# A change to a kernel

A Trainium2 kernel in Tile. Each change is traced through the code before it is run; then its result is given, and at the end why.

## The inputs

From the reference program:

~~~python
D_MODEL = 1024
BATCH = 1
SEQ = 1024
DEPTH = 1
D_MIX = D_MODEL
ATT_WIDTH = D_MIX // 2
SSD_WIDTH = D_MIX - ATT_WIDTH
HEAD_DIM = 64
N_Q_HEADS = ATT_WIDTH // HEAD_DIM
N_KV_HEADS = 2
Q_PER_KV = N_Q_HEADS // N_KV_HEADS
ROPE_AXIS_DIM = HEAD_DIM // 2
ROPE_THETA = 10000.0
Q_BLOCK = 128
GRID_W = 64
SSD_HEAD_DIM = 64
SSD_HEADS = SSD_WIDTH // SSD_HEAD_DIM
SSD_GROUPS = 2
HEADS_PER_GROUP = SSD_HEADS // SSD_GROUPS
D_STATE = 128
CONV_WIDTH = 5
CONV_CH = SSD_WIDTH + 2 * SSD_GROUPS * D_STATE
CHUNK = 128
N_DIRS = 2
D_FF = 2816
PLE_DIM = 256
N_NORMS = 4
ALPHA = (2.0 * DEPTH) ** 0.25
BETA = (8.0 * DEPTH) ** -0.25
SPLIT_SIZES = [N_Q_HEADS * HEAD_DIM, N_KV_HEADS * HEAD_DIM, N_KV_HEADS * HEAD_DIM,
               SSD_WIDTH, SSD_WIDTH, SSD_GROUPS * D_STATE, SSD_GROUPS * D_STATE,
               N_DIRS * SSD_HEADS]
IN_PROJ_WIDTH = sum(SPLIT_SIZES)
SPLIT_POINTS = [int(v) for v in np.cumsum(SPLIT_SIZES)[:-1]]
LN_EPS = 1e-5
RMS_EPS = 1e-6
~~~

The reference program's inputs, by name, type and shape:

~~~text
x: float32 [1, 1024, 1024]
p: float32 [1, 1, 1024, 256]
ln_g: float32 [1, 4, 1024]
ln_b: float32 [1, 4, 1024]
ffn1_w_in: float32 [1, 1024, 5632]
ffn1_w_out: float32 [1, 2816, 1024]
w_in: float32 [1, 1024, 2320]
q_norm: float32 [1, 64]
k_norm: float32 [1, 64]
conv_w: float32 [1, 5, 1024]
conv_b: float32 [1, 1024]
dt_bias: float32 [1, 2, 8]
a_log: float32 [1, 2, 8]
d_skip: float32 [1, 8]
ssd_norm: float32 [1, 512]
w_out: float32 [1, 1024, 1024]
ffn2_w_in: float32 [1, 1024, 5632]
ffn2_w_out: float32 [1, 2816, 1024]
ple_w: float32 [1, 256, 1024]
ple_gate_w: float32 [1, 1024, 1024]
ple_gate_b: float32 [1, 1024]
~~~

## The kernel

This version passes the check below. Parts that the changes do not touch are left out, as marked.

~~~python
import math
from contextlib import ExitStack, contextmanager
import numpy as np
import concourse.bass as bass
import concourse.tile as tile
from concourse import mybir
F32 = mybir.dt.float32
F32R = mybir.dt.float32r
BF16 = mybir.dt.bfloat16
AF = mybir.ActivationFunctionType
ALU = mybir.AluOpType
AX = mybir.AxisListType
PSUM = bass.MemoryType.PSUM
DRAM = bass.MemoryType.DRAM
P = 128
S = 1024
D = 1024
NT = S // P
KD = D // P
DFF = 2816
NF = DFF // P
GRP = 2
HD = 64
NQ = 8
NKV = 2
SSDH = 8
ALPHA = 2.0 ** 0.25
LN_EPS = 1e-5
RMS_EPS = 1e-6
NEG = -1e30
class Layer:
    def __init__(self, ctx, tc, I, out):
        self.ctx, self.tc, self.nc, self.I, self.out = ctx, tc, tc.nc, I, out
        self.const = ctx.enter_context(tc.tile_pool(name="const", bufs=1))
        self.big = ctx.enter_context(tc.tile_pool(name="big", bufs=2, space=PSUM))
        self.sm = ctx.enter_context(tc.tile_pool(name="sm", bufs=4, space=PSUM))
        self.dram = ctx.enter_context(tc.tile_pool(name="dram", bufs=1, space=DRAM))
        self.small = ctx.enter_context(tc.tile_pool(name="small", bufs=4))
        self.xp = ctx.enter_context(tc.tile_pool(name="xp", bufs=1))
        nc = self.nc
        self.ident = self.const.tile([P, P], F32, name="ident")
        nc.sync.dma_start(out=self.ident, in_=I["ident"])
        self.mhalf = self.const.tile([P, 16], F32, name="mhalf")
        nc.gpsimd.memset(self.mhalf, -0.5)
        self.pend = []
    def psb(self):
        return self.big.tile([P, 1024], F32, name="big")
    def pss(self):
        return self.sm.tile([P, 512], F32, name="sm")
    @contextmanager
    def in_order(self, *engines):
        cur = self.nc.cur_bb
        traced = cur.bb.instructions
        last = traced[-1]
        yield
        assert self.nc.cur_bb is cur
        start = next(k for k in reversed(range(len(traced))) if traced[k] is last) + 1
        dep = mybir.DependencyInfo(mybir.DependencyClass.NoSync, mybir.DependencyReason.DATA)
        before = {}
        for i in traced[start:]:
            if i.engine in engines:
                if i.engine in before:
                    self.tc.add_manual_dep(i, before[i.engine].name, dep, reason="in_order")
                before[i.engine] = i
    def lo(self, out, full, hi):
        self.nc.vector.tensor_tensor(out=out, in0=full, in1=hi.bitcast(F32), op=ALU.subtract)
    def open_ring(self, ctx, n):
        self.ring = ctx.enter_context(self.tc.tile_pool(name="ring", bufs=n, side="right"))
    def open_raw(self, ctx, n):
        self.rp = ctx.enter_context(self.tc.tile_pool(name="rawp", bufs=n, side="right"))
    def raw(self, src, n=1024):
        r = self.rp.tile([P, 1024], F32, name="raw")
        self.nc.sync.dma_start(out=r[:, :n], in_=src)
        return r
    def split(self, src, n=512, pool=None):
        b = (pool or self.ring).tile([P, 2, 512], F32R, name="blk")
        self.nc.scalar.copy(out=b[:, 0, :n], in_=src)
        self.lo(b[:, 1, :n], src, b[:, 0, :n])
        return b
    def wload(self, src, pool=None):
        r = self.raw(src)
        return [self.split(r[:, i * 512:(i + 1) * 512], pool=pool) for i in range(2)]
    def mm3(self, ps, pairs):
        n = 3 * len(pairs)
        i = 0
        for (ah, al), (bh, bl) in pairs:
            for a, b in ((ah, bl), (al, bh), (ah, bh)):
                self.nc.tensor.matmul(ps, lhsT=a, rhs=b, start=(i == 0), stop=(i == n - 1))
                i += 1
    def newton(self, r, v, n):
        V = self.nc.vector
        t = self.small.tile([P, 16], F32, name="rs_t")[:, :n]
        V.tensor_tensor(out=t, in0=r, in1=r, op=ALU.mult)
        V.tensor_tensor(out=t, in0=t, in1=v, op=ALU.mult)
        V.tensor_scalar(out=t, in0=t, scalar1=-0.5, scalar2=1.5, op0=ALU.mult, op1=ALU.add)
        V.tensor_tensor(out=r, in0=r, in1=t, op=ALU.mult)
    def rsqrt(self, out, v, n):
        self.nc.gpsimd.tensor_tensor(out=out, in0=v, in1=self.mhalf[:, :n], op=ALU.pow)
        self.newton(out, v, n)
    def new_xT(self):
        return [[self.xp.tile([P, KD, 512], F32R, name=f"x{'hl'[j]}{h}") for j in range(2)] for h in range(2)]
    def load_ln(self, ctx, i, pool=None):
        nc = self.nc
        pool = pool or ctx.enter_context(self.tc.tile_pool(name=f"lnp{i}", bufs=1))
        g = pool.tile([P, D], F32, name="ln_g")
        b = pool.tile([P, D], F32, name="ln_b")
        nc.sync.dma_start(out=g, in_=self.I["ln_g"][i:i + 1, :].broadcast_to([P, D]))
        nc.sync.dma_start(out=b, in_=self.I["ln_b"][i:i + 1, :].broadcast_to([P, D]))
        return g, b
    def ln_stats(self, a):
        nc = self.nc
        st = self.small.tile([P, 2, 6], F32, name="ln_st")
        for i in range(2):
            nc.vector.bn_stats(st[:, i], a[:, i * 512:(i + 1) * 512])
        mv = self.small.tile([P, 2], F32, name="ln_mv")
        nc.vector.bn_aggr(mv, st)
        v = self.small.tile([P, 1], F32, name="ln_v")
        nc.vector.tensor_scalar(out=v, in0=mv[:, 1:2], scalar1=LN_EPS / ALPHA ** 2, scalar2=None, op0=ALU.add)
        r = self.small.tile([P, 1], F32, name="ln_r")
        nc.gpsimd.tensor_tensor(out=r, in0=v, in1=self.mhalf[:, :1], op=ALU.pow)
        return a, mv, v, r
    def ln_apply(self, a, mv, v, r, gb):
        nc = self.nc
        self.newton(r, v, 1)
        nb = self.small.tile([P, 1], F32, name="ln_nb")
        nc.vector.scalar_tensor_tensor(out=nb, in0=mv[:, 0:1], scalar=-1.0, in1=r, op0=ALU.mult, op1=ALU.mult)
        nc.scalar.activation(out=a, in_=a, func=AF.Identity, bias=nb, scale=r)
        nc.vector.tensor_tensor(out=a, in0=a, in1=gb[0], op=ALU.mult)
        nc.gpsimd.tensor_tensor(out=a, in0=a, in1=gb[1], op=ALU.add)
    def ln_last(self, a, mv, v, r, gb, out):
        nc = self.nc
        self.newton(r, v, 1)
        nb = self.small.tile([P, 1], F32, name="ln_nb")
# ... lines 134 to 143 left out
    def to_xT(self, a, xT, t):
        nc = self.nc
        ps = self.psb().rearrange("p (k t) -> p k t", t=P)
        for k in range(KD):
            nc.tensor.transpose(out=ps[:, k], in_=a[:, k * P:(k + 1) * P], identity=self.ident)
        h, c = t // 4, (t % 4) * P
        hi = xT[h][0][:, :, c:c + P]
        nc.scalar.copy(out=hi, in_=ps)
        self.lo(xT[h][1][:, :, c:c + P], ps, hi)
    def pop(self, n=1):
        for _ in range(n):
            if self.pend:
                self.pend.pop(0)()
    def new_xS(self, ctx):
        pool = ctx.enter_context(self.tc.tile_pool(name="xE", bufs=1))
        x = self.new_xT()
        e = [[pool.tile([P, 4, 512], F32R, name=f"xE{i}{'hl'[j]}") for j in range(2)] for i in range(3)]
        lo, hi = slice(0, 4), slice(4, 8)
        X = {"B11": [v[:, lo] for v in x[0]], "B21": [v[:, hi] for v in x[0]],
             "T1": [v[:, lo] for v in x[1]], "B22": [v[:, hi] for v in x[1]]}
        for i in range(3):
            X[f"T{i + 2}"] = [v[:, :] for v in e[i]]
        return x, X
    def put(self, X, name, k, c, src):
        hi, lo = X[name]
        self.nc.scalar.copy(out=hi[:, k, c], in_=src)
        self.lo(lo[:, k, c], src, hi[:, k, c])
    def xS_sums(self, X, k, c, b12, b22, b11, b21, tmp):
        V, G = self.nc.vector, self.nc.gpsimd
        t1, t2, t3 = (tmp.tile(list(b12.shape), F32, name=f"xt{i}") for i in range(3))
        V.tensor_tensor(out=t3, in0=b22, in1=b12, op=ALU.subtract)
# ... lines 175 to 179 left out
        V.tensor_tensor(out=t2, in0=b22, in1=t1, op=ALU.subtract)
# ... lines 181 to 186 left out
    def to_xS(self, a, x, X, t, tmp):
# ... lines 188 to 191 left out
        for k in range(KD):
            nc.tensor.transpose(out=ps[:, k], in_=a[:, k * P:(k + 1) * P], identity=self.ident)
        c = slice((t % 4) * P, (t % 4 + 1) * P)
        k = slice(0, 4)
        b12 = tmp.tile([P, 4, P], F32, name="xb12")
# ... lines 197 to 199 left out
    def product(self, w, x):
        ps = self.pss()
        wv = w.rearrange("p l (k c) -> p l k c", c=P)
        self.mm3(ps, [((wv[:, 0, k], wv[:, 1, k]), (x[0][:, k], x[1][:, k])) for k in range(4)])
        return ps
    def ffn_h(self, X, wi, tmp, hD):
        nc = self.nc
        V, G, A = nc.vector, nc.gpsimd, nc.scalar
        def half(name):
            return tmp.tile([P, 512], F32, name=name)
        def first(f):
            g, u = self.raw(wi[f, 0]), self.raw(wi[f, 1])
            a11, a12, a21, a22 = g[:, :512], g[:, 512:], u[:, :512], u[:, 512:]
            p1 = half("p1")
            A.copy(out=p1, in_=self.product(self.split(a11), X["B11"]))
            sg = tmp.tile([P, S], F32, name="sg")
            V.tensor_tensor(out=sg[:, :512], in0=p1, in1=self.product(self.split(a12), X["B21"]), op=ALU.add)
            return a11, a12, a21, a22, p1, sg
# ... lines 218 to 243 left out
    def ffn_out(self, t, hs, ws, acc):
        ps = self.psb()
        c = slice((t % 4) * P, (t % 4 + 1) * P)
        for n in range(2):
            self.mm3(ps[:, n * 512:(n + 1) * 512], [((h[t // 4][:, 0, c], h[t // 4][:, 1, c]), (w[n][:, 0], w[n][:, 1])) for h, w in zip(hs, ws)])
        self.nc.vector.scalar_tensor_tensor(out=acc[t], in0=ps, scalar=0.5 / ALPHA, in1=acc[t], op0=ALU.mult, op1=ALU.add)
    def ffn_y(self, hD, wo, acc, lnp, other, after=None, mid=None):
# ... lines 251 to 279 left out
                        def apply(t=t, stats=stats):
                            self.ln_apply(*stats, lnp)
                            if after:
                                after(t)
# ... lines 284 to 287 left out
    def ple(self, tmp):
        nc, I = self.nc, self.I
        self.eD = self.dram.tile([NT, P, D], F32, name="eD")
        pT = [self.wload(I["pT"][:, k]) for k in range(2)]
        we = [self.wload(I["we"][n]) for n in range(2)]
        for t in range(NT):
# ... lines 294 to 297 left out
            e = tmp.tile([P, D], F32, name="sg")
            nc.scalar.copy(out=e, in_=ps)
            nc.sync.dma_start(out=self.eD[t], in_=e)
    def in_proj(self, c, xT):
        nc, tc, I = self.nc, self.tc, self.I
        vpool = c.enter_context(tc.tile_pool(name="qkv", bufs=1))
        V = vpool.tile([P, NT, NKV, 2, HD], F32R, name="V")
        pool = c.enter_context(tc.tile_pool(name="qk", bufs=1))
        K = pool.tile([P, NKV, 2, S], F32R, name="K")
        Q = pool.tile([P, NQ, S], F32R, name="Q")
        self.qkv = (Q, K, V)
        const = self.const
        self.dt = const.tile([P, NT, 16], F32, name="dt")
        with ExitStack() as c2:
            self.qkv_part(c2, xT)
        with ExitStack() as c2:
            self.xn_pool, wk = (c2.enter_context(tc.tile_pool(name=n, bufs=2)) for n in ("xturn", "xwork"))
            prep = self.ssd_prep(c2.enter_context(tc.tile_pool(name="prep", bufs=1)))
            self.xbc_part(c2, wk, xT, prep)
    def bcast(self, pool, name, key, n):
        t = pool.tile([P, n], F32, name=name)
        self.nc.sync.dma_start(out=t, in_=self.I[key].broadcast_to([P, n]))
        return t
    def kv_weights(self, part):
        if part == 0:
            self.wkv = []
        for k in ((0,), (3, 6))[part]:
            n = min(3, KD - k)
            r = self.raw(self.I["wkv"][:, k * 272:(k + n) * 272], n * 272)
            self.wkv += [self.split(r[:, i * 272:(i + 1) * 272], 272) for i in range(n)]
    def kv(self, t, xT):
        h, cc = t // 4, slice((t % 4) * P, (t % 4 + 1) * P)
        ps = self.pss()
        prs = []
        for k in range(KD):
            w = self.wkv[k][:, :, :272]
            prs.append(((xT[h][0][:, k, cc], xT[h][1][:, k, cc]), (w[:, 0], w[:, 1])))
        self.mm3(ps[:, :272], prs)
        return ps
    def q_weights(self):
        self.wq = [b for i in range(4) for b in self.wload(self.I["wq"][i])]
    def qq(self, t, xT):
        h, cc = t // 4, slice((t % 4) * P, (t % 4 + 1) * P)
        ps = self.pss()
        prs = []
        for k in range(KD):
            w = self.wq[k]
            prs.append(((xT[h][0][:, k, cc], xT[h][1][:, k, cc]), (w[:, 0], w[:, 1])))
        self.mm3(ps, prs)
        return ps
    def qkv_part(self, c, xT):
        nc, tc, I = self.nc, self.tc, self.I
        Q, K, V = self.qkv
        tabs = c.enter_context(tc.tile_pool(name="tabs", bufs=1))
        wk = c.enter_context(tc.tile_pool(name="qwork", bufs=2))
        cs = tabs.tile([P, NT, HD], F32, name="cs")
        sn = tabs.tile([P, NT, HD], F32, name="sn")
        nc.sync.dma_start(out=cs, in_=I["cs"])
        nc.sync.dma_start(out=sn, in_=I["sn"])
        dtb = self.bcast(tabs, "dtb", "dt_bias", 16)
        T = {}
        def tables(nm, scale):
            w = self.bcast(tabs, f"w_{nm}", f"{nm}n", HD)
            ws = self.bcast(tabs, f"ws_{nm}", f"{nm}ns", HD)
            T1 = tabs.tile([P, NT, HD], F32, name="T1")
            T2 = tabs.tile([P, NT, HD], F32, name="T2")
            for t_, a, b in ((T1, cs, w), (T2, sn, ws)):
                nc.vector.scalar_tensor_tensor(out=t_, in0=a, scalar=scale, in1=b.unsqueeze(1).broadcast_to([P, NT, HD]), op0=ALU.mult, op1=ALU.mult)
            T[nm] = (T1, T2)
        def norm(ps, nh):
            v = ps.rearrange("p (h d) -> p h d", d=HD)
            sq = wk.tile([P, nh, HD], F32, name="sq")
            nc.scalar.activation(out=sq, in_=v, func=AF.Square)
            ss = self.small.tile([P, 16], F32, name="ss")[:, :nh]
            nc.vector.reduce_sum(ss, sq, axis=AX.X)
            nc.vector.tensor_scalar(out=ss, in0=ss, scalar1=1.0 / HD, scalar2=RMS_EPS, op0=ALU.mult, op1=ALU.add)
            r = self.small.tile([P, 16], F32, name="qr")[:, :nh]
            nc.gpsimd.tensor_tensor(out=r, in0=ss, in1=self.mhalf[:, :nh], op=ALU.pow)
            return v, nh, sq, ss, r
        def rope(v, nh, m, ss, r, nm, t):
            self.newton(r, ss, nh)
            qn = wk.tile([P, nh, HD], F32, name="qn")
            nc.vector.tensor_tensor(out=qn, in0=v, in1=r.unsqueeze(2).broadcast_to([P, nh, HD]), op=ALU.mult)
            T1, T2 = (x[:, t] for x in T[nm])
            H2 = HD // 2
            for a in range(2):
                o = slice(a * H2, (a + 1) * H2)
                i = slice((1 - a) * H2, (2 - a) * H2)
                nc.vector.tensor_tensor(out=m[:, :, o], in0=qn[:, :, i], in1=T2[:, o].unsqueeze(1).broadcast_to([P, nh, H2]), op=ALU.mult)
            nc.vector.tensor_tensor(out=qn, in0=qn, in1=T1.unsqueeze(1).broadcast_to([P, nh, HD]), op=ALU.mult)
            nc.vector.tensor_tensor(out=qn, in0=qn, in1=m, op=ALU.add)
            return qn
        NK = NKV * HD
        late = []
        def kv_front(t, ps):
            nc.vector.tensor_tensor(out=self.dt[:, t], in0=ps[:, 256:272], in1=dtb, op=ALU.add)
            vv = ps[:, NK:2 * NK].rearrange("p (g d) -> p g d", d=HD)
            st = norm(ps[:, :NK], NKV)
            nc.scalar.copy(out=V[:, t, :, 0], in_=vv)
            self.lo(V[:, t, :, 1], vv, V[:, t, :, 0])
            return st
        def kv_back(t, st):
            kn = rope(*st, "k", t).unsqueeze(2).broadcast_to([P, NKV, 2, HD])
            kd = wk.tile([P, NKV, 2, 2, HD], F32R, name="qs", bufs=3)
            nc.scalar.copy(out=kd[:, :, 0], in_=kn)
            def turn():
                pt = self.pss().rearrange("p (g j t) -> p g j t", g=NKV, j=2)
                for g in range(NKV):
                    for j in range(2):
                        nc.tensor.transpose(out=pt[:, g, j], in_=kd[:, g, j].rearrange("p a d -> p (a d)").bitcast(F32), identity=self.ident)
                nc.scalar.copy(out=K[:, :, :, t * P:(t + 1) * P], in_=pt)
            late.append(turn)
            return kd[:, :, 1], kn, kd[:, :, 0]
        def q_front(t, ps):
            return norm(ps, NQ)
        def q_back(t, st):
            qs = wk.tile([P, NQ, 2, HD], F32R, name="qs", bufs=3)
            qn = rope(*st, "q", t)
            nc.scalar.copy(out=qs[:, :, 0], in_=qn)
            def turn():
                pt = self.psb().rearrange("p (h t) -> p h t", t=P)
                qv = qs.bitcast(F32)
                for hh in range(NQ):
                    nc.tensor.transpose(out=pt[:, hh], in_=qv[:, hh].rearrange("p a d -> p (a d)"), identity=self.ident)
                nc.scalar.copy(out=Q[:, :, t * P:(t + 1) * P], in_=pt)
            late.append(turn)
            return qs[:, :, 1], qn, qs[:, :, 0]
        backs, los = [], []
        def step(t, ps, front, back):
            if len(late) > 1 or not front:
                late.pop(0)()
            st = front(t, ps) if front else None
            if los:
                self.lo(*los.pop())
            if backs:
                los.append(backs.pop()())
            if front:
                backs.append(lambda: back(t, st))
        tables("q", HD ** -0.5)
        for t in range(NT):
            ps = self.qq(t, xT)
# ... lines 439 to 447 left out
        self.x0 = self.xbc_gemm(0, xT, 1)
        assert not late and not backs and not los
    def xbc_weights(self, j):
        return [b.rearrange("p l (k c) -> p l k c", c=P) for b in self.wload(self.I["wx"][j])]
    def xbc_half(self, w, xT, h, ps):
        self.mm3(ps, [((w[k // 4][:, 0, k % 4], w[k // 4][:, 1, k % 4]), (xT[h][0][:, k], xT[h][1][:, k])) for k in range(KD)])
    def xbc_gemm(self, j, xT, n):
        w = self.xbc_weights(j)
        ps = self.psb()
        for h in range(2):
            self.xbc_half(w, xT, h, ps[:, h * 512:(h + 1) * 512])
            if h or n == 1:
                self.pop(2)
        return ps
    def xbc_part(self, c, wk, xT, prep):
        nc, tc, I = self.nc, self.tc, self.I
        tabs = c.enter_context(tc.tile_pool(name="xtab", bufs=1))
        cw = tabs.tile([P, 8, 6], F32, name="cw")
        nc.sync.dma_start(out=cw, in_=I["cw"])
        self.xbn = self.dram.tile([NT, P, 768], F32, name="xbn")
        self.bcT = self.dram.tile([P, 4, S], F32, name="bcT")
        def conv(j, a, ps, c, n, o0, o1, first):
            if first:
                m = slice(max(c, o0), min(c + n, o1))
                nc.scalar.activation(out=a[:, m], in_=ps[:, m.start - c:m.stop - c], func=AF.Identity, bias=cw[:, j, 5:6], scale=cw[:, j, 2:3])
            for tap in (0, 1, 3, 4):
                d = tap - 2
                o = slice(max(o0, c - d), min(o1, c + n - d))
                if o.start < o.stop:
                    nc.vector.scalar_tensor_tensor(out=a[:, o], in0=ps[:, o.start + d - c:o.stop + d - c], scalar=cw[:, j, tap:tap + 1], in1=a[:, o], op0=ALU.mult, op1=ALU.add)
        for j in range(8):
            a = wk.tile([P, S], F32, name="conv")
# ... lines 480 to 499 left out
            if j < 6:
                xn = self.xn_pool.tile([P, NT, P], F32, name="xn_t")
                def turn(half, a=a, xn=xn, j=j):
                    pt = self.pss().rearrange("p (c t) -> p c t", t=P)
                    for q in range(4):
                        cc = half * 4 + q
                        nc.tensor.transpose(out=pt[:, q], in_=a[:, cc * P:(cc + 1) * P], identity=self.ident)
                    nc.scalar.copy(out=xn[:, half * 4:half * 4 + 4], in_=pt)
                    if half:
                        nc.sync.dma_start(out=self.xbn[:, :, j * P:(j + 1) * P].rearrange("c t d -> t c d"), in_=xn)
                self.pend += [lambda t=turn: t(0), lambda t=turn: t(1)]
    def z_weights(self, pool):
        self.wz = [b for i in range(4) for b in self.wload(self.I["wz"][i], pool)]
    def z_part(self, c, xT, between):
        nc, tc = self.nc, self.tc
        wk = c.enter_context(tc.tile_pool(name="zwork", bufs=2))
        self.zd = self.dram.tile([NT, P, 512], F32, name="zd")
        for t in range(NT):
# ... lines 518 to 527 left out
            z = wk.tile([P, 512], F32, name="z")
            nc.scalar.activation(out=z, in_=ps, func=AF.Silu)
            nc.sync.dma_start(out=self.zd[t], in_=z)
    def ssd_prep(self, wk):
        nc, tc, I = self.nc, self.tc, self.I
        V = nc.vector
        N16 = NT * 16
        def tmp(nm, dt=F32):
            return wk.tile([P, N16], dt, name=nm)
        x = self.dt.rearrange("p c j -> p (c j)")
        m, u, den, z, z2, p = (tmp(n) for n in ("pm", "pu", "pden", "pz", "pz2", "pp"))
        V.tensor_scalar(out=m, in0=x, scalar1=-1.0, scalar2=None, op0=ALU.mult)
        V.tensor_tensor(out=u, in0=m, in1=x, op=ALU.max)
        nc.scalar.activation(out=u, in_=u, func=AF.Exp, scale=-1.0)
        V.tensor_scalar(out=den, in0=u, scalar1=2.0, scalar2=None, op0=ALU.add)
        V.reciprocal(den, den)
        V.tensor_tensor(out=z, in0=u, in1=den, op=ALU.mult)
        V.tensor_tensor(out=z2, in0=z, in1=z, op=ALU.mult)
        V.tensor_scalar(out=p, in0=z2, scalar1=1.0 / 19, scalar2=None, op0=ALU.mult)
        for d in (17, 15, 13, 11, 9, 7, 5, 3):
            V.scalar_tensor_tensor(out=p, in0=p, scalar=1.0 / d, in1=z2, op0=ALU.add, op1=ALU.mult)
        V.scalar_tensor_tensor(out=p, in0=p, scalar=1.0, in1=z, op0=ALU.add, op1=ALU.mult)
        V.tensor_scalar(out=m, in0=x, scalar1=0.0, scalar2=None, op0=ALU.max)
        V.scalar_tensor_tensor(out=x, in0=p, scalar=2.0, in1=m, op0=ALU.mult, op1=ALU.add)
        A = self.bcast(wk, "pa", "a_log", 16)
        nc.scalar.activation(out=A, in_=A, func=AF.Exp)
        ldt = wk.tile([P, 2, NT, 8], F32, name="ldt")
        for d in range(2):
            V.tensor_scalar(out=ldt[:, d], in0=self.dt[:, :, d * 8:d * 8 + 8], scalar1=1e-37, scalar2=None, op0=ALU.max)
        nc.scalar.activation(out=ldt, in_=ldt, func=AF.Ln)
        adt = wk.tile([P, 2, NT, 8], F32, name="adt")
        for d in range(2):
            V.scalar_tensor_tensor(out=adt[:, d], in0=self.dt[:, :, d * 8:d * 8 + 8], scalar=-1.0, in1=A[:, d * 8:d * 8 + 8].unsqueeze(1).broadcast_to([P, NT, 8]), op0=ALU.mult, op1=ALU.mult)
        tri = wk.tile([P, 3, P], F32, name="tri")
        nc.sync.dma_start(out=tri, in_=I["tri"])
        yield
        ps = self.pss()
        for d in range(2):
            nc.tensor.matmul(ps[:, d * 64:(d + 1) * 64], lhsT=tri[:, d], rhs=adt[:, d].rearrange("p c h -> p (c h)"), start=True, stop=True)
        nc.tensor.matmul(ps[:, 128:256], lhsT=tri[:, 2], rhs=adt.rearrange("p d c h -> p (d c h)"), start=True, stop=True)
        self.Fn = wk.tile([P, NT, 16], F32, name="Fn")
        for d in range(2):
            nc.scalar.copy(out=self.Fn[:, :, d * 8:d * 8 + 8], in_=ps[:, d * 64:(d + 1) * 64].rearrange("p (c j) -> p c j", j=8))
        const = self.const
        self.eF = const.tile([P, NT, 16], F32, name="eF")
        nc.scalar.activation(out=self.eF, in_=self.Fn, func=AF.Exp)
        self.cd = const.tile([P, NT, 16], F32, name="cd")
        self.sdt = const.tile([P, NT, 16], F32, name="sdt")
        for d in range(2):
            j = slice(d * 8, d * 8 + 8)
            tot = ps[:, 128 + d * 64:192 + d * 64].rearrange("p (c j) -> p c j", j=8)
            nc.scalar.activation(out=self.cd[:, :, j], in_=tot, func=AF.Exp)
            V.tensor_tensor(out=self.sdt[:, :, j], in0=tot, in1=self.Fn[:, :, j], op=ALU.subtract)
        nc.scalar.activation(out=self.sdt, in_=self.sdt, func=AF.Exp)
        V.tensor_tensor(out=self.sdt, in0=self.sdt, in1=self.dt, op=ALU.mult)
        self.sc = [self.dram.tile([2, 3, NT, 8, P], BF16, name=f"sc{i}") for i in range(2)]
        pr = self.pss()
        pl = self.pss()
        for d in range(2):
            nc.tensor.matmul(pr[0:64, d * P:(d + 1) * P], lhsT=adt[:, d].rearrange("p c h -> p (c h)"), rhs=tri[:, d], start=True, stop=True)
            nc.tensor.transpose(out=pl[0:64, d * P:(d + 1) * P], in_=ldt[:, d].rearrange("p c h -> p (c h)"), identity=self.ident)
        FT = [wk.tile([64, 2, P], F32, name=f"FT{i}") for i in range(2)]
        nc.scalar.copy(out=FT[0], in_=pr[0:64, 0:256].rearrange("p (d l) -> p d l", d=2))
        V.tensor_tensor(out=FT[1], in0=FT[0], in1=pl[0:64, 0:256].rearrange("p (d l) -> p d l", d=2), op=ALU.subtract)
        for w in range(2):
            parts = wk.tile([64, 3, 2, P], BF16, name="Fparts")
            for i in range(3):
                V.tensor_copy(parts[:, i], FT[w])
                if i < 2:
                    V.tensor_tensor(out=FT[w], in0=FT[w], in1=parts[:, i], op=ALU.subtract)
            for d in range(2):
                nc.sync.dma_start(out=self.sc[w][d].rearrange("i c h l -> (c h) i l"), in_=parts[:, :, d])
    def attention(self, c, mixT):
        nc, tc = self.nc, self.tc
        Q, K, V = self.qkv
        pp = c.enter_context(tc.tile_pool(name="prob", bufs=2))
        ev = c.enter_context(tc.tile_pool(name="attev", bufs=1))
        pt_pool = c.enter_context(tc.tile_pool(name="ptp", bufs=2))
        units = [(qh, hp, hh) for qh in range(2) for hp in range(NQ // 2) for hh in range(2)]
        st = {}
        def scores(i):
            qh, hp, hh = units[i // 4]
            qt, h = i % 4, hp * 2 + hh
            if qt == 0:
                if hh == 0:
                    st[qh, hp] = dict(
                        raw=ev.tile([P, 512], F32, name="a_raw", bufs=2),
                        rsum=self.small.tile([P, 2, 4], F32, name="rsum"))
                st[qh, hp, hh] = [pt_pool.tile([P, KD, 512], F32R, name=n) for n in ("pth", "ptl")]
            q0 = qh * 512 + qt * P
            ps = self.psb()
            for n in range(2):
                for j in range(2):
                    nc.tensor.matmul(ps[:, n * 512:(n + 1) * 512], lhsT=Q[:, h, q0:q0 + P], rhs=K[:, h // 4, j, n * 512:(n + 1) * 512], start=j == 0, stop=j == 1)
            return ps
        def softmax(i, ps):
            qh, hp, hh = units[i // 4]
            qt = i % 4
            nm = self.small.tile([P, 1], F32, name="nm")
            nc.vector.tensor_reduce(out=nm, in_=ps, axis=AX.X, op=ALU.max, negate=True)
            pr = pp.tile([P, S], F32, name="pr")
            nc.scalar.activation(out=pr, in_=ps, func=AF.Exp, bias=nm, scale=1.0, accum_out=st[qh, hp]["rsum"][:, hh, qt:qt + 1])
            st[i] = pr
        def turn(i):
            qh, hp, hh = units[i // 4]
            qt = i % 4
            pth, ptl = st[qh, hp, hh]
            pr = st.pop(i)
            los = []
            for half in range(2):
                pt = self.pss().rearrange("p (k t) -> p k t", t=P)
                for k in range(4):
                    kk = half * 4 + k
                    nc.tensor.transpose(out=pt[:, k], in_=pr[:, kk * P:(kk + 1) * P], identity=self.ident)
                hi = pth[:, half * 4:half * 4 + 4, qt * P:(qt + 1) * P]
                nc.scalar.copy(out=hi, in_=pt)
                los.append((ptl[:, half * 4:half * 4 + 4, qt * P:(qt + 1) * P], pt, hi))
            return los
        def values(u, part):
            qh, hp, hh = units[u]
            g = (hp * 2 + hh) // 4
            pth, ptl = st[qh, hp, hh]
            if part == 0:
                st["po"] = self.pss()
            po = st["po"]
            for k in (2 * part, 2 * part + 1):
                vw = V[:, k, g].rearrange("p a d -> p (a d)")
                nc.tensor.matmul(po, lhsT=vw, rhs=pth[:, k], start=k == 0, stop=False)
                nc.tensor.matmul(po, lhsT=vw, rhs=ptl[:, k], start=False, stop=k == KD - 1)
            if part < 3:
                return
            del st[qh, hp, hh]
            raw, rsum = st[qh, hp]["raw"], st[qh, hp]["rsum"]
            tmp = ev.tile([64, 512], F32, name="a_tmp")
            nc.scalar.copy(out=tmp, in_=po[64:128])
            nc.vector.tensor_tensor(out=raw[hh * 64:(hh + 1) * 64], in0=po[0:64], in1=tmp, op=ALU.add)
            if hh:
                rinv = self.small.tile([P, 2, 4], F32, name="rinv")
                nc.vector.reciprocal(rinv, rsum)
                rx = ev.tile([P, 4, 2, 64], F32, name="rx")
                nc.gpsimd.tensor_copy(rx, rinv.rearrange("p h q -> p q h").unsqueeze(3).broadcast_to([P, 4, 2, 64]))
                st["norm"] = (qh, hp, rx, raw)
        def normalise():
            if "norm" not in st:
                return
            qh, hp, rx, raw = st.pop("norm")
            R = self.pss()
            for qt in range(4):
                nc.tensor.matmul(R[:, qt * P:(qt + 1) * P], lhsT=rx[:, qt].rearrange("p h d -> p (h d)"), rhs=self.ident, start=True, stop=True)
            nc.vector.tensor_tensor(out=raw, in0=raw, in1=R, op=ALU.mult)
            hi = mixT[qh][0][:, hp]
            nc.gpsimd.tensor_copy(hi, raw)
            nc.gpsimd.tensor_tensor(out=mixT[qh][1][:, hp], in0=raw, in1=hi.bitcast(F32), op=ALU.subtract)
        n = 4 * len(units)
        for i in range(n + 8):
            ps = scores(i) if i < n else None
            los = turn(i - 2) if 2 <= i < n + 2 else []
            if 6 <= i < n + 6:
                values((i - 6) // 4, (i - 6) % 4)
            if (i - 6) % 4 == 1:
                normalise()
            if ps is not None:
                softmax(i, ps)
            for a in los:
                self.lo(*a)
    def ssd(self, c, mixT, prepare, filler):
        nc, tc, I = self.nc, self.tc, self.I
        V, G = nc.vector, nc.gpsimd
        late = c.enter_context(tc.tile_pool(name="slate", bufs=2))
        one = c.enter_context(tc.tile_pool(name="sone", bufs=1))
        ld = c.enter_context(tc.tile_pool(name="sload", bufs=4))
        ep = c.enter_context(tc.tile_pool(name="sexp", bufs=2))
        two = c.enter_context(tc.tile_pool(name="stwo", bufs=2))
        LT = one.tile([59, NT, P], BF16, name="LT")
        RT = [one.tile([59, 8, P], BF16, name=f"RT{b}") for b in range(2)]
        mask = one.tile([P, 2, P], BF16, name="mask")
        idb = one.tile([P, P], BF16, name="idb")
        mraw = ep.tile([P, 2, P], F32, name="mraw", tag="Eb", bufs=3)
        nc.sync.dma_start(out=mraw, in_=I["mask"])
        V.tensor_copy(mask, mraw)
        V.tensor_copy(idb, self.ident)
        rraw = ep.tile([59, 8, P], F32, name="rraw", tag="Ef")
        nc.sync.dma_start(out=rraw, in_=I["rows"])
        for b in range(2):
            V.tensor_copy(RT[b], rraw)
        V.memset(LT, 1.0)
        for d in range(2):
            for i in range(3):
                nc.sync.dma_start(out=LT[32 * d + 3 + 8 * i:32 * d + 11 + 8 * i], in_=self.sc[1][d, i].rearrange("c h l -> h c l"))
        dsk = self.bcast(one, "dsk", "d_skip", 8)
        def heads(ap):
            return ap.rearrange("p (h d) -> p h d", d=HD)
        def hb(small):
            return small.unsqueeze(2).broadcast_to([P, 8, HD])
        def load_chunk(ch):
            xb = ld.tile([P, 768], F32, name="xb")
            nc.sync.dma_start(out=xb, in_=self.xbn[ch])
            bc = ld.tile([P, 4, P], F32, name="bc")
            nc.sync.dma_start(out=bc, in_=self.bcT[:, :, ch * P:(ch + 1) * P])
            loaded[ch] = xb, bc
        def rows(ch):
            for d in range(2):
                nc.sync.dma_start(out=RT[ch % 2][32 * d:32 * d + 3], in_=self.sc[0][d, :, ch])
        loaded = {}
        rows(NT - 1)
        for ch in (NT - 1, NT - 2):
            load_chunk(ch)
        rows(NT - 2)
        snorm = late.tile([P, 512], F32, name="snorm", bufs=1)
        nc.sync.dma_start(out=snorm, in_=I["ssd_norm"].broadcast_to([P, 512]))
        def offdiag(state, d, ch, bc, y):
            po = self.pss()
            for g in range(2):
                nc.tensor.matmul(po[:, g * 256:(g + 1) * 256], lhsT=bc[:, 2 + g], rhs=state[:, g * 256:(g + 1) * 256], start=True, stop=True)
            t_ = two.tile([P, 512], F32, name="toff")
            V.tensor_tensor(out=heads(t_), in0=heads(po), in1=hb(self.eF[:, ch, d * 8:d * 8 + 8]), op=ALU.mult)
            (G if d else V).tensor_tensor(out=y, in0=y, in1=t_, op=ALU.add)
        def next_state(state, d, ch, xb):
            xs = two.tile([P, 512], F32, name="xs")
            G.tensor_tensor(out=heads(xs), in0=heads(xb[:, :512]), in1=hb(self.sdt[:, ch, d * 8:d * 8 + 8]), op=ALU.mult)
            pS = self.pss()
            for g in range(2):
                nc.tensor.matmul(pS[:, g * 256:(g + 1) * 256], lhsT=xb[:, 512 + g * P:512 + (g + 1) * P], rhs=xs[:, g * 256:(g + 1) * 256], start=True, stop=True)
            new = two.tile([P, 512], F32, name="state")
            if state is None:
                V.tensor_copy(new, pS)
            else:
                G.tensor_tensor(out=heads(new), in0=heads(state), in1=hb(self.cd[:, ch, d * 8:d * 8 + 8]), op=ALU.mult)
                V.tensor_tensor(out=new, in0=new, in1=pS, op=ALU.add)
            return new
        yd = self.dram.tile([NT, P, 512], F32, name="yd")
        def front(ch):
            if ch > 1:
                load_chunk(ch - 2)
            xb, bc = loaded.pop(ch)
            rt = RT[ch % 2]
            if ch < NT - 2:
                rows(ch)
            E = []
            for d in range(2):
                pD = self.psb()
                for n in range(2):
                    o = pD[:, n * 512:(n + 1) * 512]
                    nc.tensor.matmul(o, lhsT=idb, rhs=mask[:, d].unsqueeze(1).broadcast_to([P, 4, P]), start=True, stop=False)
                    nc.tensor.matmul(o, lhsT=LT[32 * d:32 * d + 27, ch], rhs=rt[32 * d:32 * d + 27, n * 4:n * 4 + 4], start=False, stop=True)
                e = ep.tile([P, 8, P], F32, name=("Ef", "Eb")[d], bufs=2 + d)
                nc.scalar.activation(out=e.rearrange("p a b -> p (a b)"), in_=pD, func=AF.Exp)
                E.append(e)
            pcb = self.pss()
            for g in range(2):
                nc.tensor.matmul(pcb[:, g * P:(g + 1) * P], lhsT=bc[:, g], rhs=bc[:, 2 + g], start=True, stop=True)
            cb = two.tile([P, 2, P], F32, name="cb")
            nc.scalar.copy(out=cb, in_=pcb[:, :256].rearrange("p (g l) -> p g l", g=2))
            return xb, bc, E, cb
        def mid(ch, xb, bc, E, cb):
            x = heads(xb[:, :512])
            y = two.tile([P, 512], F32, name="y", bufs=3)
            G.tensor_tensor(out=heads(y), in0=x, in1=hb(dsk), op=ALU.mult)
            V.tensor_tensor(out=E[1], in0=E[1], in1=E[0], op=ALU.add)
            W = E[1]
            for g in range(2):
                V.tensor_tensor(out=W[:, 4 * g:4 * g + 4], in0=W[:, 4 * g:4 * g + 4], in1=cb[:, g].unsqueeze(1).broadcast_to([P, 4, P]), op=ALU.mult)
            return W, y
        def back(ch, xb, bc, W, y):
            py = self.pss()
            for h in range(8):
                nc.tensor.matmul(py[:, h * HD:(h + 1) * HD], lhsT=W[:, h], rhs=xb[:, h * HD:(h + 1) * HD], start=True, stop=True)
            V.tensor_tensor(out=y, in0=y, in1=py, op=ALU.add)
            nc.sync.dma_start(out=yd[ch], in_=y)
        st = None
        F, B = {}, {}
        for i in range(NT + 2):
            ch = NT - 1 - i
            if ch >= 0:
                F[ch] = front(ch)
            if i == 1:
                prepare()
            if 0 <= ch + 1 < NT:
                c1 = ch + 1
                xb, bc, E, cb = F.pop(c1)
                B[c1] = (c1, xb, bc) + mid(c1, xb, bc, E, cb)
                if st is not None:
                    offdiag(st, 1, c1, bc, B[c1][4])
                if c1 > 0:
                    st = next_state(st, 1, c1, xb)
            if ch + 2 < NT:
                back(*B.pop(ch + 2))
            if i in (4, 6, 8):
                filler()
        st = None
        prev = None
        def load_left(ch):
            load_chunk(ch)
            zs = late.tile([P, 512], F32, name="zs")
            nc.sync.dma_start(out=zs, in_=self.zd[ch])
            y = two.tile([P, 512], F32, name="y2")
            nc.sync.dma_start(out=y, in_=yd[ch])
            loaded[ch] += zs, y
        load_left(0)
        for ch in range(NT):
            if ch < NT - 1:
                load_left(ch + 1)
            xb, bc, zs, y = loaded.pop(ch)
            if st is not None:
                offdiag(st, 0, ch, bc, y)
            if ch < NT - 1:
                st = next_state(st, 0, ch, xb)
            G.tensor_tensor(out=y, in0=y, in1=zs, op=ALU.mult)
            ss = self.small.tile([P, 2], F32, name="yss")
            for g in range(2):
                sq = late.tile([P, 256], F32, name="ysq")
                nc.scalar.activation(out=sq, in_=y[:, g * 256:(g + 1) * 256], func=AF.Square, accum_out=ss[:, g:g + 1])
            V.tensor_scalar(out=ss, in0=ss, scalar1=1.0 / 256, scalar2=RMS_EPS, op0=ALU.mult, op1=ALU.add)
            r = self.small.tile([P, 2], F32, name="yr")
            self.rsqrt(r, ss, 2)
            for g in range(2):
                o = slice(g * 256, (g + 1) * 256)
                V.scalar_tensor_tensor(out=y[:, o], in0=y[:, o], scalar=r[:, g:g + 1], in1=snorm[:, o], op0=ALU.mult, op1=ALU.mult)
            if ch < 5:
                filler()
            def turn(ch=ch, y=y):
                pt = self.pss().rearrange("p (k t) -> p k t", t=P)
                for k in range(4):
                    nc.tensor.transpose(out=pt[:, k], in_=y[:, k * P:(k + 1) * P], identity=self.ident)
                cc = slice((ch % 4) * P, (ch % 4 + 1) * P)
                hi = mixT[ch // 4][0][:, 4:8, cc]
                nc.scalar.copy(out=hi, in_=pt)
                self.lo(mixT[ch // 4][1][:, 4:8, cc], pt, hi)
            if prev:
                prev()
            prev = turn
        prev()
    def out_proj(self, t, half, wm, mixT, a):
        nc = self.nc
        h, cc = t // 4, slice((t % 4) * P, (t % 4 + 1) * P)
        for n in range(2):
            m = slice(n * 512, (n + 1) * 512)
            ps = self.pss()
            self.mm3(ps, [((mixT[h][0][:, half * 4 + k, cc], mixT[h][1][:, half * 4 + k, cc]), (wm[k][n][:, 0], wm[k][n][:, 1])) for k in range(4)])
            nc.vector.scalar_tensor_tensor(out=a[:, m], in0=ps, scalar=1.0 / ALPHA, in1=a[:, m], op0=ALU.mult, op1=ALU.add)
    def gate(self, c, xT, acc, lnp):
        nc, tc, I = self.nc, self.tc, self.I
        wk = c.enter_context(tc.tile_pool(name="gwork", bufs=2))
        one = c.enter_context(tc.tile_pool(name="gone", bufs=1))
        gb = self.bcast(one, "gb", "ple_gate_b", D)
        more = c.enter_context(tc.tile_pool(name="ring4", bufs=6))
        wg = []
        for i in range(8):
            wg += self.wload(I["wg"][i // 4, i % 4], self.ring if i < 5 else more)
        waiting = []
        for t in range(NT):
            h, cc = t // 4, slice((t % 4) * P, (t % 4 + 1) * P)
            e = wk.tile([P, D], F32, name="ge")
            nc.sync.dma_start(out=e, in_=self.eD[t])
            for n in range(2):
                m = slice(n * 512, (n + 1) * 512)
                ps = self.pss()
                self.mm3(ps, [((xT[h][0][:, k, cc], xT[h][1][:, k, cc]), (wg[n * 8 + k][:, 0], wg[n * 8 + k][:, 1])) for k in range(KD)])
                if n:
                    self.pop()
                s = wk.tile([P, 512], F32, name="gs")
                nc.vector.tensor_tensor(out=s, in0=ps, in1=gb[:, m], op=ALU.add)
                nc.scalar.activation(out=s, in_=s, func=AF.Sigmoid)
                nc.vector.tensor_tensor(out=s, in0=s, in1=e[:, m], op=ALU.mult)
                nc.vector.scalar_tensor_tensor(out=acc[t][:, m], in0=s, scalar=1.0 / ALPHA, in1=acc[t][:, m], op0=ALU.mult, op1=ALU.add)
            stats = self.ln_stats(acc[t])
            if waiting:
                waiting.pop()()
            def apply(t=t, stats=stats):
                o = self.out[t * P:(t + 1) * P, :]
                if t == NT - 1:
                    return self.ln_last(*stats, lnp, o)
                self.ln_apply(*stats, lnp)
                nc.sync.dma_start(out=o, in_=acc[t])
            waiting.append(apply)
        waiting.pop()()
    def dump(self, name, ap):
        if name in self.I.get("_dbg", {}):
            self.nc.sync.dma_start(out=self.I["_dbg"][name], in_=ap)
    def ffn_work(self, c, i):
        one = c.enter_context(self.tc.tile_pool(name=f"fw{i}", bufs=1))
        class Work:
            def tile(self, shape, dt, name):
                return one.tile(shape, dt, name=name, bufs=2 if name in ("p1", "sg") else 1)
        return Work()
    def run(self):
        nc, tc, I = self.nc, self.tc, self.I
# ... lines 915 to 919 left out
        y0 = self.dram.tile([NT, P, D], F32, name="y0")
        hD = self.dram.tile([NF, P, S], F32, name="hD0")
        with ExitStack() as c:
            _, X = self.new_xS(c)
# ... lines 924 to 933 left out
        with ExitStack() as c:
            ap = c.enter_context(tc.tile_pool(name="acc0", bufs=1))
            acc = [ap.tile([P, D], F32, name=f"acc0_{t}") for t in range(NT)]
            lnp = self.load_ln(c, 0)
            other = c.enter_context(tc.tile_pool(name="ring2", bufs=8))
            for t in range(NT):
                nc.sync.dma_start(out=acc[t], in_=I["x"][t * P:(t + 1) * P, :])
            def after(t):
                nc.sync.dma_start(out=y0[t], in_=acc[t])
                if stop == 1:
                    nc.sync.dma_start(out=self.out[t * P:(t + 1) * P, :], in_=acc[t])
# ... lines 945 to 951 left out
        self.open_raw(rctx, 2)
        with ExitStack() as c:
            self.in_proj(c, xT)
            rctx.close()
            wctx.close()
            mixT = self.new_xT()
            with ExitStack() as c2:
                self.attention(c2, mixT)
        self.open_ring(wctx, 10)
        self.open_raw(rctx, 2)
        y1 = self.dram.tile([NT, P, D], F32, name="y1")
        wm = []
        done = []
        with ExitStack() as c:
            rp = c.enter_context(tc.tile_pool(name="accr", bufs=2))
            def prepare():
                wm.extend(self.wload(I["wm"][k]) for k in range(4))
            def filler():
                t = len(done)
                done.append(t)
                a = rp.tile([P, D], F32, name="accr")
                nc.sync.dma_start(out=a, in_=y0[t])
                self.out_proj(t, 0, wm, mixT, a)
                nc.sync.dma_start(out=y1[t], in_=a)
            self.ssd(c, mixT, prepare, filler)
        y2 = self.dram.tile([NT, P, D], F32, name="y2")
        hD = self.dram.tile([NF, P, S], F32, name="hD1")
        xctx = ExitStack()
        X = None
        wm = [self.wload(I["wm"][4 + k]) for k in range(4)]
        with ExitStack() as xc:
            pool = xc.enter_context(tc.tile_pool(name="xE", bufs=1))
            x = [None, None]
            lo, hi = slice(0, 4), slice(4, 8)
            X = {f"T{i + 2}": [pool.tile([P, 4, 512], F32R, name=f"xE{i}{'hl'[j]}") for j in range(2)] for i in range(3)}
            with ExitStack() as c:
                tmp = c.enter_context(tc.tile_pool(name="xtmp", bufs=2))
                rp = c.enter_context(tc.tile_pool(name="acc1", bufs=4))
                lnp = self.load_ln(c, 1)
                waiting = []
                for t in range(NT):
                    a = rp.tile([P, D], F32, name="acc1")
# ... lines 994 to 998 left out
                    def apply(t=t, a=a, stats=stats):
                        self.ln_apply(*stats, lnp)
                        nc.sync.dma_start(out=y2[t], in_=a)
                        if stop == 3:
                            nc.sync.dma_start(out=self.out[t * P:(t + 1) * P, :], in_=a)
# ... lines 1004 to 1006 left out
                    if t == 3:
                        x[0] = [self.xp.tile([P, KD, 512], F32R, name=f"x{'hl'[j]}0") for j in range(2)]
# ... lines 1009 to 1011 left out
                    if t == 7:
                        x[1] = [self.xp.tile([P, KD, 512], F32R, name=f"x{'hl'[j]}1") for j in range(2)]
# ... lines 1014 to 1025 left out
        with ExitStack() as c:
            ap = c.enter_context(tc.tile_pool(name="acc2", bufs=1))
            acc = [ap.tile([P, D], F32, name=f"acc2_{t}") for t in range(NT)]
            with ExitStack() as c2:
                lnp = self.load_ln(c2, 2)
                other = c2.enter_context(tc.tile_pool(name="ring3", bufs=8))
# ... lines 1032 to 1038 left out
def layer_kernel(tc, I, out):
    with ExitStack() as ctx:
        layer = Layer(ctx, tc, I, out)
        with layer.in_order(mybir.EngineType.PE):
            layer.run()
def host_arrays(inputs):
    f = {k: np.asarray(v, np.float32) if np.asarray(v).dtype == np.float32 else np.asarray(v) for k, v in inputs.items()}
    c = np.ascontiguousarray
    A = {}
# ... lines 1048 to 1057 left out
    w = f["w_in"][0]
    perm = np.concatenate([np.arange(0, HD, 2), np.arange(1, HD, 2)])
    q = w[:, :512].reshape(D, NQ, HD)[:, :, perm].reshape(D, 512)
    k = w[:, 512:640].reshape(D, NKV, HD)[:, :, perm].reshape(D, 128)
    v = w[:, 640:768]
    z = w[:, 768:1280]
# ... lines 1064 to 1066 left out
    def two(m):
        return c(m.reshape(4, 2, P, 512).transpose(0, 2, 1, 3).reshape(4, P, 1024))
# ... lines 1069 to 1084 left out
    A["a_log"] = c(f["a_log"][0].reshape(1, 16))
    A["d_skip"] = c(f["d_skip"][0].reshape(1, 8))
    A["ssd_norm"] = c(f["ssd_norm"])
    A["ple_gate_b"] = c(f["ple_gate_b"])
    A["ident"] = np.eye(P, dtype=np.float32)
    i = np.arange(P)
    le = (i[:, None] <= i[None, :]).astype(np.float32)
    A["tri"] = c(np.stack([le, le.T, np.ones((P, P), np.float32)], 1))
    A["mask"] = c(np.stack([(1 - le) * np.float32(NEG), (1 - le.T) * np.float32(NEG)], 1))
    rows = np.zeros((59, 8, P), np.float32)
    for part in range(3):
        for h in range(8):
            rows[3 + part * 8 + h, h] = -1.0
            rows[35 + part * 8 + h, h] = -1.0
    A["rows"] = rows
    t = np.arange(S)
    inv = np.float32(10000.0) ** (-np.arange(0, 32, 2, dtype=np.float32) / np.float32(32))
    ang = np.concatenate([(t // 64).astype(np.float32)[:, None] * inv, (t % 64).astype(np.float32)[:, None] * inv], -1).astype(np.float32)
    co, si = np.cos(ang).astype(np.float32), np.sin(ang).astype(np.float32)
    A["cs"] = c(np.concatenate([co, co], -1).reshape(NT, P, HD).transpose(1, 0, 2))
    A["sn"] = c(np.concatenate([-si, si], -1).reshape(NT, P, HD).transpose(1, 0, 2))
    return A
def kernel(**inputs):
# ... lines 1108 to 1110 left out
    arrays, I = {}, {}
    for name, a in host_arrays(inputs).items():
        arrays[f"in_{name}_dram"] = a
        I[name] = nc.dram_tensor(f"in_{name}_dram", a.shape, mybir.dt.from_np(a.dtype), kind="ExternalInput").ap()
    out = nc.dram_tensor("out_0_dram", (S, D), F32, kind="ExternalOutput").ap()
    with tile.TileContext(nc, schedule_with_timeline_sim=True) as tc:
        layer_kernel(tc, I, out)
    r = _run(nc, [arrays], core_ids=[0])
    return r.results[0]["out_0_dram"].reshape(1, S, D)
~~~

## The check

Each version is built for the chip and then run in the instruction-level simulator with its race detector on. The run must end, and the outputs must be finite and agree with the reference within bounds. A version can fail by a data race, a semaphore race, a deadlock, NaN or inf, wrong values, a read of memory that it has not written, or a refusal by the build. The simulator fills memory that was never written with NaN and refuses most reads of bytes that still belong to an earlier tile. Tile gives a tile its slot at its first write; tiles of one tag take their slots in the order in which the code first writes them, while other ready work may be reordered; a deadlock over slots is found when the kernel is built.

## Change 1, to the kernel above

~~~diff
--- before.py
+++ after.py
@@ -702,23 +702,6 @@
         RT = [one.tile([59, 8, P], BF16, name=f"RT{b}") for b in range(2)]
         mask = one.tile([P, 2, P], BF16, name="mask")
         idb = one.tile([P, P], BF16, name="idb")
-        mraw = ep.tile([P, 2, P], F32, name="mraw", tag="Eb", bufs=3)
-        nc.sync.dma_start(out=mraw, in_=I["mask"])
-        V.tensor_copy(mask, mraw)
-        V.tensor_copy(idb, self.ident)
-        rraw = ep.tile([59, 8, P], F32, name="rraw", tag="Ef")
-        nc.sync.dma_start(out=rraw, in_=I["rows"])
-        for b in range(2):
-            V.tensor_copy(RT[b], rraw)
-        V.memset(LT, 1.0)
-        for d in range(2):
-            for i in range(3):
-                nc.sync.dma_start(out=LT[32 * d + 3 + 8 * i:32 * d + 11 + 8 * i], in_=self.sc[1][d, i].rearrange("c h l -> h c l"))
-        dsk = self.bcast(one, "dsk", "d_skip", 8)
-        def heads(ap):
-            return ap.rearrange("p (h d) -> p h d", d=HD)
-        def hb(small):
-            return small.unsqueeze(2).broadcast_to([P, 8, HD])
         def load_chunk(ch):
             xb = ld.tile([P, 768], F32, name="xb")
             nc.sync.dma_start(out=xb, in_=self.xbn[ch])
@@ -729,12 +712,29 @@
             for d in range(2):
                 nc.sync.dma_start(out=RT[ch % 2][32 * d:32 * d + 3], in_=self.sc[0][d, :, ch])
         loaded = {}
-        rows(NT - 1)
-        for ch in (NT - 1, NT - 2):
-            load_chunk(ch)
-        rows(NT - 2)
-        snorm = late.tile([P, 512], F32, name="snorm", bufs=1)
-        nc.sync.dma_start(out=snorm, in_=I["ssd_norm"].broadcast_to([P, 512]))
+        with self.in_order(mybir.EngineType.SP):
+            rraw = ep.tile([59, 8, P], F32, name="rraw", tag="Ef")
+            nc.sync.dma_start(out=rraw, in_=I["rows"])
+            mraw = ep.tile([P, 2, P], F32, name="mraw", tag="Eb", bufs=3)
+            nc.sync.dma_start(out=mraw, in_=I["mask"])
+            V.memset(LT, 1.0)
+            for d in range(2):
+                for i in range(3):
+                    nc.sync.dma_start(out=LT[32 * d + 3 + 8 * i:32 * d + 11 + 8 * i], in_=self.sc[1][d, i].rearrange("c h l -> h c l"))
+            load_chunk(NT - 1)
+            for b in range(2):
+                V.tensor_copy(RT[b], rraw)
+                rows(NT - 1 - b)
+            load_chunk(NT - 2)
+            V.tensor_copy(mask, mraw)
+            V.tensor_copy(idb, self.ident)
+            dsk = self.bcast(one, "dsk", "d_skip", 8)
+            snorm = late.tile([P, 512], F32, name="snorm", bufs=1)
+            nc.sync.dma_start(out=snorm, in_=I["ssd_norm"].broadcast_to([P, 512]))
+        def heads(ap):
+            return ap.rearrange("p (h d) -> p h d", d=HD)
+        def hb(small):
+            return small.unsqueeze(2).broadcast_to([P, 8, HD])
         def offdiag(state, d, ch, bc, y):
             po = self.pss()
             for g in range(2):
~~~

### Trace

1. The diff, in order.
 - Hunk 1 removes the setup block: `mraw` (tag Eb), `mask`, `idb`, `rraw` (tag Ef), the copies into both `RT[b]`, the memset and six DMAs into `LT`, `dsk`, and the helpers `heads` and `hb`.
 - Hunk 2 removes `rows(NT - 1)`, both chunk loads, `rows(NT - 2)` and `snorm`. It puts the whole setup in `with self.in_order(mybir.EngineType.SP)`, in the order `rraw`, `mraw`, `LT`, chunk 7, a loop of copy plus `rows(NT - 1 - b)`, chunk 6, `mask`, `idb`, `dsk`, `snorm`. The helpers follow the block.
 - Buffers touched include RT[0], RT[1], LT, mask, idb, tags Ef, Eb, xb, bc, and DRAM reads of `sc`, `xbn`, `bcT`. No PSUM bank is touched.

2. Are all names bound before use? `load_chunk` and `rows` are defined above the block, and `loaded = {}` precedes the first `load_chunk(NT - 1)`. `rows` closes over RT, created above. `heads`, `hb` and `dsk` are first called inside `mid`, which runs later. `snorm` is read in the second loop. All names are bound.

3. Does the nested `in_order` behave? The outer one covers PE and records its `last` at its entry in `layer_kernel`, after `Layer` is constructed; the inner one takes `traced[-1]` at its own entry. After the yield it scans the new instructions and chains those on SP. No `If` or loop block opens inside, so `cur_bb` is unchanged. The edges go from each SP instruction to the previous SP one, with class NoSync, which removes no semaphore.

4. Can the SP chain close a cycle? The chain is rraw, mraw, six LT loads, xb7, bc7, rows(7) twice, rows(6) twice, xb6, bc6, dsk, snorm. The LT loads wait for the memset, which reads nothing. `rows(7)` needs earlier writes of its RT tile; `rows(6)` needs the copy of RT[0], which needs rraw, the first DMA. Every wait points backward in code order, so no cycle appears.

5. Do the slots fit? Ef has two slots: rraw takes one, and `e` of ch 7 the next. Eb has three: mraw takes one, with ch 7 and ch 6 after it. Each setup tile is released after its copies, which depend only on its load. `sload` has 4 slots for each of xb and bc; chunks 7 and 6 take two, and `front(7)` adds chunk 5. Within each tag the order of first writes is as before, and no size changes.

6. Does `LT` still get its ones? `V.memset(LT, 1.0)` comes first, then DMAs fill 32d+3 to 32d+26 in steps of 8 partitions. Rows 0:3 and 32:35 stay 1.0. This is unchanged, and the memset/DMA overlap is a tracked write after write, so the order holds.

7. Which RT tile does each trip of the new loop touch? `rows(ch)` writes `RT[ch % 2][32 * d:32 * d + 3]`.
 - b = 0: `V.tensor_copy(RT[0], rraw)`, then `rows(7)`, and 7 % 2 = 1, so the DMAs write RT[1] partitions 0:3 and 32:35.
 - b = 1: `V.tensor_copy(RT[1], rraw)`, then `rows(6)`, and 6 % 2 = 0, so the DMAs write RT[0] partitions 0:3 and 32:35.
 The two trips are crossed. RT[0] is copied and then gets its rows: correct for chunk 6. RT[1] gets its rows first and the full 59-partition copy second.

8. Is the overlap on RT[1] a race? The DMA writes and the later copy touch the same bytes of one tile, and Tile tracks write after write and emits the wait. The copy therefore lands after the DMA on every schedule. It is ordered, and ordered the wrong way round for the data. The first DMA into RT[1] needs no earlier bytes, so nothing unwritten is read.

9. What does the copy put in partitions 0:3 and 32:35? In `host_arrays`, `rows = np.zeros((59, 8, P))` sets only indices 3 + part*8 + h and 35 + part*8 + h to -1. The first three rows of each direction are 0. After the copy, RT[1] holds zeros where chunk 7's three bf16 parts of F should stand.

10. Is that repaired before the read? `front(7)` uses `rt = RT[7 % 2]` = RT[1]. The guard `if ch < NT - 2: rows(ch)` is false for 7 and 6. The next write of RT[1] is rows(5) in `front(5)`, after chunk 7's matmuls. So chunk 7 reads zeros. Chunks 5, 3 and 1 get their rows afresh; chunk 6 is right.

11. What exponent results? `pD` is mask plus LT.T @ rt. The rows with LT = 1 should give F[l]; the other 24 rows give -(F[s] - ldt[s]) per head. Intended: F[l] - F[s] + ln dt[s], which stays bounded on the unmasked side since F is a running sum of the negative `adt`. Now the exponent is -F[s] + ln dt[s], where -F[s] is the sum of dt * exp(a_log) over up to 128 tokens. The compensating negative term is gone, in both directions. The masked side still has -1e30 and gives 0.

12. Finite or not? fp32 exp overflows near 88.7, an average of about 0.69 per token of dt * A over the chunk. Even below that, y enters `AF.Square, accum_out=ss`, and y beyond about 1e19 squares to inf, which needs an exponent of only about 44, or 0.34 per token. With ss = inf, `pow` gives 0 and `newton` forms 0 * 0 * inf, a NaN. With A = exp(a_log) and dt from a softplus, 16 head and direction pairs each have a chance to pass that. The values of `a_log` and `dt_bias` are not printed, so the size cannot be formed exactly. Moderate decays would instead leave finite wrong rows 896 to 1023.

13. Do bad values reach the output? `back(7)` adds `py` to y and stores `yd[7]`. The forward pass loads it, gates it with zs, normalises it, and `turn` writes it into `mixT[1]`. `out_proj`, which lies in the partly omitted part of `run` for the second half, feeds tokens of chunk 7. RMS normalisation would not restore direction, since the error varies with head.

14. Remaining places: mask and idb are copied before `front(7)`, and their readers on PE depend on the DVE copies through tracked tiles. `dsk` and `snorm` are loaded later but still ahead of their traced readers.

15. Weighing: no build, slot or race fault was found. The certain fault is the crossed RT index, which wipes chunk 7's F rows on every schedule. The unbalanced exponent grows with the chunk's total decay, so an overflow to inf and then NaN is the likelier first sign, with finite wrong values the alternative if decays are small.

Verdict before the run: it produces NaN or inf (chance of passing: 2 in 100).

### Result

The version produced NaN or inf.

~~~text
NonfiniteError: dt.float32@big_9323_set:[[1024, 128], [1, 1024]]_acted has 1081 nonfinite elements, 0.824737548828125%
~~~

## Trying a fix

Step 7 found the crossed index. The message's `big` tile of [128, 1024] fits `pD`, and `acted` its `AF.Exp`: 1081 of 131072 results, 0.8247 percent, overflowed, as in step 12. The copy must fill the RT tile that `rows(NT - 1 - b)` writes next.

~~~diff
--- before.py
+++ after.py
@@ -724,5 +724,5 @@
             load_chunk(NT - 1)
             for b in range(2):
-                V.tensor_copy(RT[b], rraw)
+                V.tensor_copy(RT[1 - b], rraw)
                 rows(NT - 1 - b)
             load_chunk(NT - 2)
~~~

Trip 0 now copies into RT[1] before `rows(7)` and trip 1 into RT[0] before `rows(6)`, so both chunks keep their F rows. Each row load now waits for its copy, which waits for `rraw`, the first load of the SP chain, so no wait turns back. No tile or slot changes. The remaining risk is a fault that the overflow hid, perhaps in the SP order; the traced dependencies make that unlikely. Chance of passing: 94 in 100.

The patched version passed the check.

The run confirms the cause and that no further fault in the reordering shows under this check; the patched version was not run on a chip. The patch cures the fault: each fill now precedes the row loads of its own tile. It gives up nothing of the change, since chunk 7's rows still come first and the SP chain stays, and it adds no ordering beyond what the data needs.

## Why change 1 failed

The deciding rule comes from the code and its tracked order: a fill of a whole tile must precede the partial write that it would erase, because writes that overlap are kept in code order, whether or not that order is right. Before the change, both `RT[b]` copies ran before any `rows` call, so it did not matter which tile a call wrote. A chip, not run, would execute the same ordered overwrite and be harmed.

The trace in hindsight. The forecast was right, by the true cause; steps 7 to 10 decided it. Steps 4 and 5 each hold a false statement. Step 4 says "`rows(7)` needs earlier writes of its RT tile"; in the failing version nothing writes RT[1] before `rows(7)`, as step 7 shows, and the absence of a cycle still holds. In the patched version such a write does exist, the copy of trip 0. Step 5 says that the copies of each setup tile "depend only on its load"; in the failing version the copy of `rraw` into RT[1] also waits for the DMAs of `rows(7)`, by the write after write of step 8. Those DMAs wait for nothing that needs the slot of `rraw`, so the slots still fit. Step 12 left the magnitude open, because `a_log` and `dt_bias` are not printed, so the choice of inf over finite wrong values rested on a likelihood. The message points to the exponential itself, so the longer route through `AF.Square` and `newton` was not needed for the first report.

To carry over. When a reordering interleaves a full-tile fill with partial loads into alternating buffers, evaluate both buffer indices for every trip and check that each fill precedes the partial load of the same buffer; tracked ordering keeps a wrong code order wrong.
